# A change to a kernel

A Trainium2 kernel in raw Bass. Each change is traced through the code before it is run; then its result is given, and at the end why.

## The inputs

From the reference program:

~~~python
D_MODEL = 2048
BATCH = 1
SEQ = 512
DEPTH = 1
D_MIX = D_MODEL
WIDTH_A = D_MIX // 2
WIDTH_B = D_MIX - WIDTH_A
CHUNK = 128
HEADS_A = 8
DH_A = WIDTH_A // HEADS_A
HEADS_B = 16
DH_B = WIDTH_B // HEADS_B
Q_BLOCK = 128
EPS = 1e-6
SPLIT_SIZES = (WIDTH_A, WIDTH_A, WIDTH_A, WIDTH_B, WIDTH_B, WIDTH_B, WIDTH_B, HEADS_B)
D_IN = sum(SPLIT_SIZES)
DEPTH_2 = 2
GRID_W = 64
CTX_LEN = 256
GLA_HEADS = 4
GLA_DK = 256
GLA_DV = 256
GLA_KEY_W = GLA_HEADS * GLA_DK
GLA_VAL_W = GLA_HEADS * GLA_DV
GLA_GATE_RANK = 16
GLA_TAU = 16.0
GLA_CHUNK = 64
CONV_W = D_MODEL // 2
CONV_K = 3
POOL_W = D_MODEL
POOL_WINDOWS = (2, 4, 8, 16)
POOL_GROUP = POOL_W // len(POOL_WINDOWS)
E_SIZES = (GLA_KEY_W, GLA_VAL_W, GLA_GATE_RANK, GLA_GATE_RANK, GLA_KEY_W, GLA_VAL_W,
           CONV_W, CONV_W, CONV_W, CONV_W)
E_IN = sum(E_SIZES)
E_STATE_COLS = GLA_KEY_W + GLA_VAL_W + 2 * GLA_GATE_RANK
E_MIX = GLA_VAL_W + CONV_W
O_IN = 2 * POOL_W
LN_EPS = 1e-5
_drawn_inputs = setup_inputs
def setup_inputs(seed=0):
    out = dict(first_inputs(seed))
    for name, value in second_inputs(seed + 1).items():
        if name != "x":
            out[name + "_2"] = value
    return out
def setup_inputs(seed=0):
    import zlib
    import numpy as np
    out = dict(_drawn_inputs(seed))
    spreads = {}
    factors = {'b_ada': 4.917,
     'ln_v_b': 8.0,
     'ctx_2': 8.0,
     'c_ctx_2': 8.0,
     'b_ada_2': 6.424,
     'w_gate_f_2': 8.0,
     'b_gate_f_2': 8.0,
     'w_gate_b_2': 8.0,
     'b_gate_b_2': 8.0,
     'gla_norm_w_2': 47.913,
     'pool_scale_2': 46.305}
    for name, (base, spread) in spreads.items():
        noise = np.random.default_rng([zlib.crc32(name.encode()), seed]).standard_normal(out[name].shape)
        drawn = base * np.exp(spread * noise) if base else spread * noise
        out[name] = jnp.asarray(drawn.astype(out[name].dtype))
    for name, factor in factors.items():
        out[name] = (out[name] * factor).astype(out[name].dtype)
    return out
~~~

## The kernel

This version passes the check below. Parts that the changes do not touch are left out, as marked.

~~~python
import numpy as np
import concourse.bass as bass
from concourse import mybir
P = 128
D = 2048
S = 512
SC = 256
KT = D // P
GC = 512
NT = S // P
NTC = SC // P
EPS, LN_EPS = 1e-6, 1e-5
ALPHA = float(np.float32(4.0 ** 0.25))
TAU = 16.0
HEADS_A, HEADS_B, DH_B = 8, 16, 64
GLA_HEADS, DK = 4, 256
GRID_R, GRID_W = 8, 64
# ... lines 18 to 22 left out
def plan():
    g = []
    def add(name, w, col, n, mode, operand, kt=KT, tile0=0, tok=S, width=GC):
# ... lines 26 to 57 left out
    kc = 0
# ... lines 59 to 63 left out
    hosts = [("f", 0), ("q", 0), ("q", 1), ("k", 0), ("k", 1), ("v", 0), ("v", 1), ("gb", 0), ("gb", 1),
# ... lines 65 to 71 left out
GROUPS, FIRST, CHUNKS = plan()
DVE_EVAC = ("wo1", "wo2", "wo3", "xp", "pool")
N_START = 8
VEC = {}
# ... lines 76 to 86 left out
assert KT in [T_HEAD + sum(T_LEVEL[:n + 1]) for n in range(len(LEVELS))]
# ... lines 88 to 125 left out
TMP = 0
AT_X_TOK, AT_START, AT_WS_RAW = 0, 8192, 16384
AT_RSTD_X, AT_PARK = 6144, 6656
START_RING, SLABS, SLAB = 6, 4, 4
AT_VA, AT_K, AT_V, AT_WST, AT_BS, AT_F, AT_FQ = 2048, 6144, 10240, 14336, 15360, 16384, 16896
AT_NEGF, AT_LOGIT, AT_PT, AT_OTOK, AT_STAGE = 2048, 3072, 4096, 5120, 14336
ST_Q, ST_HIGH, ST_LOW = 0, 1, 2
# ... lines 133 to 138 left out
AT_RT, AT_WG, AT_VE, AT_ST, AT_VH, AT_G, AT_E, AT_M, AT_AM, AT_R, AT_QB = (
    2048, 2560, 3072, 7168, 8192, 9216, 10240, 11264, 13312, 15360, 15872)
AT_CONV, CONV_SLOTS = 3072, 7
AT_ROWS, AT_GATE = 2048, 4352
AT_OUT = 8704
ARENA = 17408
class Build:
# ... lines 146 to 157 left out
        self.acc = sb("acc", [P, 2, 2, GC])
# ... lines 159 to 164 left out
        self.small = sb("small", [P, 96])
# ... lines 166 to 168 left out
        self.stage = [nc.alloc_sbuf_tensor_at("stage_even", [P, 3, S], f32r, offset=acc_at),
                      nc.alloc_sbuf_tensor_at("stage_odd", [P, 3, S], f32r, offset=arena_at + 4 * AT_STAGE)]
        self.ps = nc.alloc_psum_tensor("ps", [P, 8, GC], f32)
# ... lines 172 to 187 left out
    def at(self, word, *shape):
        n = 1
        for k in shape:
            n *= k
        assert word + n <= ARENA, (word, shape)
        v = self.arena[:, word:word + n]
        if len(shape) == 2:
            v = v.rearrange("p (a b) -> p a b", a=shape[0])
        if len(shape) == 3:
            v = v.rearrange("p (a b c) -> p a b c", a=shape[0], b=shape[1])
        return v
    def sem(self, name):
        if name not in self.sems:
            self.sems[name] = self.nc.alloc_semaphore(name)
        return self.sems[name]
    def weight(self, g):
        name, _, part = g["w"].partition(".")
        w = self.A[name]
        w = w[0, int(part)] if part else w[0]
# ... lines 207 to 211 left out
    return (0, 1, 2, 3) if slab < SLABS - 1 else (0, 2, 1, 3)
def slab_input(B, slab):
    return B.at(TMP if slab % 2 else AT_VA, SLAB, S)
def ordinal(n):
# ... lines 216 to 221 stand in the diff
def sync_program(B, sp):
    A, sem, at = B.A, B.sem, B.at
    sp.dma_start(B.const[:, :], A["const"]).then_inc(sem("const_in"), 16)
    sp.dma_start(at(AT_X_TOK, NT, D), A["x"][0].rearrange("(n p) d -> p n d", p=P)).then_inc(sem("x_in"), 16)
# ... lines 226 to 238 left out
    c = GROUPS[FIRST["f"]]["part"] * GC
# ... lines 240 to 267 left out
    def modulation(n, m):
        part, o = GROUPS[n]["part"], ordinal(n)
# ... lines 270 to 279 left out
    def stream(n, middle=None):
        pairs = GROUPS[n]["kt"] // 2
        before = n and GROUPS[n - 1]["part"] is not None
# ... lines 283 to 315 left out
    def attention_turn(r, k):
        g = GROUPS[attention_first(k)]
        def f_row(q, h):
            sp.wait_ge(sem("logits"), r * 16 + (32 * k + 8 * q + 4 * h + 4))
# ... lines 320 to 388 left out
    for n, name in enumerate(names):
# ... lines 390 to 404 left out
        if name == "f":
            sp.wait_ge(sem("op_tile"), KT)
            sp.wait_ge(sem("va_used"), 4 * SLABS)
            for r, v in enumerate(("ln_v_g", "ln_v_b")):
                sp.dma_start(at(TMP, 2, 1024)[:, r, :], A[v].to_broadcast([P, 1024])).then_inc(sem("ln_rows_in"), 16)
# ... lines 410 to 429 left out
def gate_weights(B, sp, dst, cols, signal):
    for d, (w, b) in enumerate((("w_gate_f_2", "b_gate_f_2"), ("w_gate_b_2", "b_gate_b_2"))):
# ... lines 432 to 435 left out
def head_rows(h):
    own, other = (slice(DH_B * (x % 2), DH_B * (x % 2 + 1)) for x in (h, h + 1))
    return own, other
def head_source(B, h):
    own, _ = head_rows(h)
    return B.Y[own, 8 + h // 2, :], B.at(AT_K, 8, S)[own, h // 2, :]
def pool_program(B, pool):
    nc, sem, at = B.nc, B.sem, B.at
    pool.wait_ge(sem("acc_step"), 6)
    for b in range(4 * SLABS):
        g, kt = va_block(b)
        if b >= RAW:
            pool.wait_ge(sem("va_used"), b - RAW + 1)
        pool.dma_start(B.w_raw[:, b % RAW, :, :],
                       B.weight(GROUPS[g])[:, kt:kt + 2, GROUPS[g]["col"]:GROUPS[g]["col"] + GC])\
            .then_inc(B.va_in[b % RAW], 16)
    o = ordinal(FIRST["ua"])
    for h in range(HEADS_B):
        stage = B.stage[h % 2]
        own, _ = head_rows(h)
        q, k = head_source(B, h)
        if h == 0:
            pool.wait_ge(sem("part_summed"), o)
        elif h == 1:
# ... lines 460 to 463 left out
        nc.gpsimd.tensor_copy(stage[own, ST_Q, :], q)
        nc.gpsimd.tensor_copy(stage[own, ST_HIGH, :], k)
        nc.gpsimd.drain().then_inc(sem("stage_high"), 1)
        nc.gpsimd.tensor_tensor(stage[own, ST_LOW, :], k, stage[own, ST_HIGH, :].bitcast(mybir.dt.float32),
                                mybir.AluOpType.subtract)
# ... lines 469 to 475 left out
    nc.gpsimd.memset(B.small[0:1, 95:96], 0.0).then_inc(sem("gates_cleared"), 1)
# ... lines 477 to 481 left out
    nc.gpsimd.memset(B.small[0:1, 95:96], 0.0).then_inc(sem("gates_cleared"), 1)
def row_loads(B, act):
    A, sem = B.A, B.sem
# ... lines 485 to 511 left out
def scalar_program(B, act):
    nc, sem, at, ps, Y = B.nc, B.sem, B.at, B.ps, B.Y
    ACT = mybir.ActivationFunctionType
    f32 = mybir.dt.float32
    Act = nc.scalar.activation
    def high_tile(c, width):
# ... lines 518 to 520 left out
        if c >= RING:
            act.wait_ge(sem("w_used"), c - RING + 1)
        Act(B.w_hi[:, c % RING, 0:width], B.w_raw[:, raw, c % 2, 0:width], ACT.Copy).then_inc(sem("hi_done"), 1)
    def step(n, t):
        c, k, width = GROUPS[n]["kc"], GROUPS[n]["kt"], GROUPS[n]["width"]
        after = GROUPS[n + 1]["width"] if n + 1 < len(GROUPS) else 0
# ... lines 527 to 530 left out
    def ahead(n):
        c, k, width = GROUPS[n]["kc"], GROUPS[n]["kt"], GROUPS[n]["width"]
        after = GROUPS[n + 1]["width"] if n + 1 < len(GROUPS) else 0
        if k == KT and after == width and not early(n) and not split_behind(n, 0) \
                and GROUPS[n]["name"] not in ("wo1", "ck", "cv", "wo2", "wo3"):
            with act.Fori(0, 2) as r:
                for t in range(c + 4, c + 12):
# ... lines 538 to 540 left out
                    act.wait_ge(sem("w_used"), r * 8 + (t - RING + 1))
                    Act(B.w_hi[:, t % RING, 0:width], B.w_raw[:, raw, t % 2, 0:width],
                        ACT.Copy).then_inc(sem("hi_done"), 1)
# ... lines 544 to 552 left out
    def split_beside(n, t):
        g = GROUPS[n]
        for operand, k in split_behind(n, t):
            if g["name"] == "gb" and t in (0, 8):
                act.wait_ge(sem("tmp_free"), tmp_uses(n) + t // 8)
            if g["name"] == "egb" and t == 0:
                act.wait_ge(sem("tmp_free"), tmp_uses(n) + 1)
# ... lines 560 to 566 left out
    def high_operand(k):
        Act(B.op_hi[:, k, :], Y[:, k, :], ACT.Copy).then_inc(sem("op_high"), 1)
# ... lines 569 to 574 left out
    def conv_ahead(n):
        for t in range(KT):
            high_tile(GROUPS[n]["kc"] + 4 + t, GC)
            for j in range(8):
                if CONV_AT[j] == (GROUPS[n]["i"], t):
                    act.wait_ge(sem(f"conv_in_{j}"), 16)
                    x = at(AT_CONV, CONV_SLOTS, 4, S)[:, j % CONV_SLOTS, 3, :]
                    Act(x, x, ACT.Silu).then_inc(sem("conv_gate"), 1)
            split_beside(n, t)
    def split_hi(operand, src, tok=S, tiles=KT, ready=None):
        if operand:
            last = max(x["kc"] + x["kt"] for x in GROUPS if x["operand"] == operand - 1)
            act.wait_ge(sem("w_used"), last)
        for t in range(tiles):
            Act(B.op_hi[:, t, 0:tok], src(t), ACT.Copy).then_inc(sem("op_high"), 1)
            if 4 <= t < 4 + early(first_use(operand)):
                step(first_use(operand), t - 4)
    def context_operand(k):
        last_host = FIRST["wo1"] + (2 if k < 12 else 3)
        act.wait_ge(sem("part_taken"), ordinal(last_host))
# ... lines 595 to 597 left out
        act.wait_ge(sem("w_used"), GROUPS[FIRST["wo1"] + 3]["kc"] + k + 1)
        x = at(TMP, 4, S)[:, k % 4, 0:SC]
        Act(x, context_slot(ps, k), ACT.Identity, scale=B.mod[:, 160 + k:161 + k], bias=B.mod[:, 144 + k:145 + k])\
            .then_inc(sem("modulated"), 1)
        nc.scalar.drain()
        Act(B.op_hi[:, k, 0:SC], x, ACT.Copy).then_inc(sem("op_high"), 1)
# ... lines 604 to 608 left out
    def norm():
# ... lines 610 to 620 left out
        Act(r, r, ACT.Exp, scale=-0.5).then_inc(sem("deviation"), 1)
# ... lines 622 to 693 left out
        Act(r, r, ACT.Ln, bias=B.eps[:, 0:1])
        nc.scalar.drain()
        Act(r, r, ACT.Exp, scale=-0.5).then_inc(sem("deviation"), 1)
# ... lines 697 to 699 left out
    def normed_operand():
        n = first_use(5)
        act.wait_ge(sem("w_used"), GROUPS[n]["kc"])
        for t in range(KT):
# ... lines 704 to 709 left out
            Act(B.op_hi[:, t, :], x, ACT.Copy).then_inc(sem("op_high"), 1)
# ... lines 711 to 723 left out
    Act(B.vec[:, 0:48], B.vec[:, 0:48], ACT.Silu).then_inc(sem("vec_ready"), 1)
    for t in range(KT):
        act.wait_ge(sem("turned"), t + 1)
        Act(Y[:, t, :], ps[:, 1 + t % 4, :], ACT.Copy).then_inc(sem("x_turned"), 1)
    norm()
    for slab in range(SLABS):
        for t in range(SLAB):
            k = SLAB * slab + t
            act.wait_ge(sem("modulated"), k + 1)
            Act(B.op_hi[:, k, :], slab_input(B, slab)[:, t, :], ACT.Copy).then_inc(sem("op_high"), 1)
    for c in range(4):
        high_tile(c, GROUPS[FIRST["f"]]["width"])
    for n, g in enumerate(GROUPS):
# ... lines 737 to 746 left out
        if name == "va":
            va = at(AT_VA, NT, 1024)[:, :, i * GC:(i + 1) * GC]
            if i == 0:
                act.wait_ge(sem("va_used"), 4 * (SLABS - 1) + 2)
                Act(va, ps[:, 0:4, :], ACT.Gelu).then_inc(B.bank_free[0], 1)
            else:
# ... lines 753 to 755 left out
                Act(va[:, 3, :], at(AT_PARK, S), ACT.Gelu).then_inc(B.bank_free[1], 1)
# ... lines 757 to 761 left out
        bank = 4 * (n % 2)
        free = B.bank_free[n % 2]
        if name not in DVE_EVAC:
            act.wait_ge(sem("w_used"), g["kc"] + g["kt"])
        banks = ps[:, bank:bank + 4, :]
        if name == "f":
# ... lines 768 to 770 left out
            Act(f, ps[96:112, bank, :], ACT.Identity, bias=B.bf[96:112, :]).then_inc(free, 1)
# ... lines 772 to 776 left out
            Act(f2, f2, ACT.Ln, bias=1.0).then_inc(sem("f_log"), 1)
            act.wait_ge(sem("value_variance"), 1)
            Act(B.small[:, 0:4], B.small[:, 0:4], ACT.Sqrt).then_inc(sem("value_deviation"), 1)
        if name == "q":
            if i == 0:
                act.wait_ge(sem("spilled"), 16)
            Act(Y[:, 8 + 4 * i:12 + 4 * i, :], banks, ACT.Copy, scale=DH_B ** -0.5).then_inc(free, 1)
        if name == "k":
            Act(at(AT_K, 8, S)[:, 4 * i:4 * i + 4, :], banks, ACT.Copy).then_inc(free, 1)
        if name == "v":
            Act(at(AT_V, NT, 1024)[:, :, i * GC:(i + 1) * GC], banks, ACT.Copy).then_inc(free, 1)
# ... lines 788 to 791 left out
        if name in TMP_USERS:
            act.wait_ge(sem("tmp_free"), tmp_uses(n) + 1)
            Act(at(TMP, 4, S), banks, ACT.Silu).then_inc(sem("tmp_full"), 1)
# ... lines 795 to 800 left out
        if name == "cr":
            Act(B.arena[0:32, AT_RC:AT_RC + SC], ps[0:32, bank, 0:SC], ACT.Copy).then_inc(free, 1)
        if name == "ck":
            Act(at(AT_KC, NTC, 1024)[:, :, i * GC:(i + 1) * GC], ps[:, bank:bank + 2, :], ACT.Copy).then_inc(free, 1)
        if name == "cv":
            Act(at(AT_VC, NTC, 1024)[:, :, i * GC:(i + 1) * GC], ps[:, bank:bank + 2, :], ACT.Copy).then_inc(free, 1)
            if i == 1:
                from_mod(3)
        if name == "r":
            act.wait_ge(sem("gates_cleared"), 2)
            Act(B.arena[0:32, AT_RT:AT_RT + S], ps[0:32, bank, :], ACT.Copy).then_inc(free, 1)
        if name == "ek":
            act.wait_ge(sem("spilled"), 80)
            Act(Y[:, 4 * i:4 * i + 4, :], banks, ACT.Copy).then_inc(free, 1)
        if name == "eq":
            Act(Y[:, 8 + 4 * i:12 + 4 * i, :], banks, ACT.Copy, scale=DK ** -0.5).then_inc(free, 1)
        if name == "ev":
            Act(at(AT_VE, NT, 1024)[:, :, i * GC:(i + 1) * GC], banks, ACT.Copy).then_inc(free, 1)
        if name == "gt":
            Act(at(AT_GATE, KT, S)[:, 4 * i:4 * i + 4, :], banks, ACT.Silu).then_inc(free, 1)
# ... lines 821 to 851 left out
UNITS = NT * HEADS_B
def attention_scalar(B, act):
    nc, sem, at, ps, Y = B.nc, B.sem, B.at, B.ps, B.Y
    ACT = mybir.ActivationFunctionType
    Act = nc.scalar.activation
    logit, p_t = at(AT_LOGIT, 2, S), at(AT_PT, 2, S)
    kc = GROUPS[FIRST["ua"]]["kc"]
    act.sem_inc(sem("p_taken"), 1)
    act.sem_inc(sem("gate_left"), 4)
    made = 4
    def high_to(tiles):
        nonlocal made
        while made < tiles:
            c = kc + made
            if c % 2 == 0:
                act.wait_ge(B.w_in[c // 2 % RAW], 16 * (c // (2 * RAW) + 1))
# ... lines 868 to 873 stand in the diff
    def stage_high(h):
        if h == 0:
            act.wait_ge(sem("part_summed"), ordinal(FIRST["ua"]))
        elif h == 1:
            act.wait_ge(sem("mixing"), HEADS_A)
            act.wait_ge(sem("mixed"), HEADS_A)
        else:
            act.wait_ge(sem("scores"), 4 * (h - 1) + 1)
        _, other = head_rows(h)
        _, k = head_source(B, h)
        Act(B.stage[h % 2][other, ST_HIGH, :], k, ACT.Copy).then_inc(sem("stage_other_high"), 1)
    stage_high(0)
# ... lines 886 to 912 stand in the diff
        nc.scalar.drain().then_inc(B.bank_free[n], 2)
def level_buffer(B, n):
    return B.at(TMP if n % 2 else AT_M, 4, S).rearrange("p (w a) s -> p w a s", w=2)
def gla_scalar(B, act):
    nc, sem, at, ps, Y = B.nc, B.sem, B.at, B.ps, B.Y
    ACT = mybir.ActivationFunctionType
    Act = nc.scalar.activation
    M, tmp, G, E = at(AT_M, 2, 2, S), at(TMP, 4, S), at(AT_G, 2, S), at(AT_E, 2, S)
    am = at(AT_AM, NT, S)
    tot = B.small[:, 0:16]
    first = FIRST["beside"]
    kc = GROUPS[first]["kc"]
# ... lines 925 to 927 left out
    act.wait_ge(sem("part_tile"), KT * ordinal(first))
    with act.Fori(0, GLA_HEADS) as i:
        made = 4
        def high_to(tiles):
            nonlocal made
            while made < tiles:
# ... lines 934 to 936 left out
                act.wait_ge(sem("w_used"), i * 32 + (c - RING + 1))
                Act(B.w_hi[:, c % RING, :], B.w_raw[:, c // 2 % RAW, c % 2, :], ACT.Copy).then_inc(sem("hi_done"), 1)
                made += 1
        def leave(k):
            act.wait_ge(sem("w_used"), i * 32 + (kc + KT * (k + 1)))
            act.wait_ge(sem("beside_stored"), i * 32 + 16 * (k + 1))
            out = B.a_raw[:, :, :, :].rearrange("p a b c -> p (a b) c")
            for b in range(4):
                Act(out[:, b, :], ps[:, b, :], ACT.Copy).then_inc(sem("beside_left"), 1)
# ... lines 946 to 949 left out
        Act(M[:, 1, :, :], Y[:, bass.ds(i * 2 + 8, 2), :], ACT.Copy).then_inc(sem("head_staged"), 1)
# ... lines 951 to 954 left out
        Act(tmp, tmp, ACT.Exp, scale=-1.0)
        high_to(6)
        nc.scalar.drain()
        for d in range(2):
            Act(tmp[:, 2 * d:2 * d + 2, :], tmp[:, 2 * d:2 * d + 2, :], ACT.Ln, bias=1.0).then_inc(sem("g_log"), 1)
        high_to(9)
        act.wait_ge(sem("totals"), i + 1)
        Act(B.small[:, 16:32], tot, ACT.Exp, scale=1.0 / TAU).then_inc(sem("block_decays"), 1)
        for n in range(len(LEVELS)):
            act.wait_ge(sem("distances"), i * len(LEVELS) + n + 1)
            x = level_buffer(B, n).rearrange("p w a s -> p (w a s)")
            Act(x, x, ACT.Exp, scale=1.0 / TAU).then_inc(sem("decays"), 1)
# ... lines 967 to 974 left out
        Act(tmp[:, 0:2, :], tmp[:, 0:2, :], ACT.Exp, scale=-1.0 / TAU)
        Act(tmp[:, 2:4, :], E, ACT.Exp, scale=1.0 / TAU).then_inc(sem("cross_decays"), 1)
        high_to(32)
        act.wait_ge(sem("cross_scores"), i + 1)
        for j in range(NT):
            if j:
                last = Act(am[:, j, 0:P * j], ps[:, 4 + j, 0:P * j], ACT.Copy)
            if j < NT - 1:
                last = Act(am[:, j, P * (j + 1):S], ps[:, 4 + j, P * (j + 1):S], ACT.Copy)
# ... lines 984 to 992 left out
        Act(at(AT_R, 1, S), at(AT_R, 1, S), ACT.Exp, scale=-0.5).then_inc(sem("o_deviation"), 1)
        high_to(36)
    nc.scalar.drain().then_inc(B.bank_free[(FIRST["egb"] - 1) % 2], GLA_HEADS + 1)
    nc.scalar.drain().then_inc(B.bank_free[FIRST["egb"] % 2], GLA_HEADS)
def tensor_program(B, pe):
    nc, sem, at, ps, Y = B.nc, B.sem, B.at, B.ps, B.Y
    f32 = mybir.dt.float32
# ... lines 1000 to 1007 stand in the diff
        return last
    def block_products(g, n, slot, t, low, taken=None):
        block, quarter = divmod(t, 4)
        if taken is not None:
            pe.wait_ge(sem("part_taken"), taken)
# ... lines 1013 to 1022 left out
    def tile_products(g, n, slot, t, low, taken=None, left=None):
        operand_low = KT * g["operand"] + g["tile0"] + t + 1
        bank = 4 * (n % 2)
# ... lines 1026 to 1028 left out
        if g["mode"] == "T":
            w, tok = g["width"], g["tok"]
            blocks = [(j, min(P, w - j * P)) for j in range((w + P - 1) // P)]
            for j, m in blocks:
# ... lines 1033 to 1036 left out
                if j == 3 and taken is not None:
                    pe.wait_ge(sem("part_taken"), taken)
# ... lines 1039 to 1047 left out
        else:
            for j in range(g["tok"] // P):
                if j == 3 and taken is not None:
                    pe.wait_ge(sem("part_taken"), taken)
# ... lines 1052 to 1060 left out
    def group(n, r=None):
# ... lines 1062 to 1065 left out
        elif n >= 2:
# ... lines 1067 to 1069 left out
        pending = n >= 2 and GROUPS[n - 2]["part"] is not None
        taken = c(ordinal(n - 1), 2) if pending else None
        hook = n >= 1 and GROUPS[n - 1]["part"] is not None
        if g["name"] in ("ek", "r") and n in (FIRST["ek"], FIRST["r"]):
            pe.wait_ge(sem("states_out"), 1 + (n == FIRST["r"]))
        for t in range(g["kt"]):
            pe.wait_ge(sem("hi_done"), c(g["kc"] + t + 1, 32))
            if by_blocks(g):
                pe.wait_ge(sem("op_tile"), KT * (g["operand"] + 1))
                block_products(g, n, (g["kc"] + t) % RING, t, g["kc"] + t + 1, taken if t == 12 else None)\
                    .then_inc(sem("w_used"), 1)
                last_sums(g["name"] == "wo3", t)
            else:
                pe.wait_ge(sem("op_high"), KT * g["operand"] + g["tile0"] + t + 1)
                tile_products(g, n, (g["kc"] + t) % RING, t, c(g["kc"] + t + 1, 32), taken if t == 0 else None)\
                    .then_inc(sem("w_used"), 1)
            if g["name"] in ("wo2", "wo3") and g["i"] == 1 and t == SHIFT_AT:
                pe.wait_ge(sem("shift_added"), ("wo2", "wo3").index(g["name"]) + 1)
# ... lines 1088 to 1099 stand in the diff
        if t == 11:
            pe.wait_ge(B.bank_free[(n - 1) % 2], (n - 1) // 2 + 1)
            pe.wait_ge(sem("squares_added"), 3 * k + 3)
            mm(ps[:, bank, :], B.ones, at(AT_SUM, S), start=True, stop=False)
            mm(ps[:, bank + 1, :], B.ones, at(AT_QSUM, S), start=True, stop=False)
        for b in {12: (0,), 13: (1,), 14: (2,), 15: (3,)}.get(t, ()):
            pe.wait_ge(sem("centred"), 7 * k + 4 + b)
            last = mm(ps[:, bank, :], B.ones, Y[:, 12 + b, :], start=False, stop=b == 3)
# ... lines 1108 to 1110 left out
            last = mm(ps[:, bank + 1, :], B.ones, at(AT_SQ, 4, S)[:, b, :], start=False, stop=b == 3)
# ... lines 1112 to 1120 left out
    def context_logits(d):
        if d == 0:
            pe.wait_ge(B.bank_free[FIRST["cr"] % 2], FIRST["cr"] // 2 + 1)
            pe.wait_ge(sem("part_taken"), ordinal(FIRST["cr"]))
# ... lines 1125 to 1147 left out
    def context_states(half):
# ... lines 1149 to 1152 left out
        else:
            pe.wait_ge(sem("ctx_keys"), 2)
            pe.wait_ge(sem("ctx_decays"), 2)
            pe.wait_ge(sem("part_taken"), ordinal(FIRST["cv"]))
# ... lines 1157 to 1206 left out
        last = turn(ps[:, 0, r * P:r * P + k], rows[0:k, r, :], k)
# ... lines 1208 to 1218 left out
        last = turn(ps[:, 5 + h // 4, h % 4 * P:(h % 4 + 1) * P], at(AT_WS_RAW, HEADS_A, P)[:, h, :])
    last.then_inc(sem("ws_turned"), 1)
    norm_squares()
    def reduce_slab(slab):
# ... lines 1223 to 1227 left out
        reduce_parts(slab % 2, ps[:, 7, :]).then_inc(sem("start_summed"), 1)
    def value_product(slab, b, k, j):
# ... lines 1230 to 1232 left out
        own = g == 1 and j == 3
# ... lines 1234 to 1262 left out
    mixer_tensor(B, pe, reduce_parts)
# ... lines 1264 to 1267 left out
    group(F["cr"])
# ... lines 1269 to 1271 left out
    group(F["r"])
    group(F["r"] + 1)
    run(F["eq"], 1)
    run(F["ev"], 1)
# ... lines 1276 to 1282 stand in the diff
    run(F["wo2"] + 2, 1)
    run(F["xp"], 1)
    run(F["xp"] + 2, 1)
    run(F["gt"], 1)
# ... lines 1287 to 1290 left out
    for j in range(4):
        pe.wait_ge(sem("scaled"), 4 * 2 + j + 1)
        for t in range(NT):
# ... lines 1294 to 1296 left out
            for q in range(4):
                last = turn(ps[:, OUT_BANK + k % 4, q * P:(q + 1) * P], Y[:, 4 * j + q, t * P:(t + 1) * P])
            last.then_inc(sem("out_turned"), 1)
def mixer_tensor(B, pe, reduce_parts):
    nc, sem, at, ps, Y = B.nc, B.sem, B.at, B.ps, B.Y
# ... lines 1302 to 1304 left out
    o = ordinal(FIRST["v"] + 2)
    pe.wait_ge(sem("part_taken"), o - 1)
    pe.wait_ge(sem("part_tile"), KT * o)
    reduce_parts((o - 1) % 2, ps[:, 7, :]).then_inc(sem("part_summed"), 1)
# ... lines 1309 to 1318 left out
    pe.sem_inc(sem("pv"), 2)
    pe.sem_inc(sem("p_turned"), 2)
    pe.sem_inc(sem("o_turned"), 2)
def attention_tensor(B, pe, tile_products):
    nc, sem, at, ps, Y = B.nc, B.sem, B.at, B.ps, B.Y
    mm = nc.tensor.matmul
    v = at(AT_V, NT, 1024)
    logit, p_t, o_tok = at(AT_LOGIT, 2, S), at(AT_PT, 2, S), at(AT_OTOK, 2, NT, P)
    kc = GROUPS[FIRST["ua"]]["kc"]
    def tile(s):
        turn, t = divmod(s, KT)
        pe.wait_ge(sem("hi_done"), kc + s + 1)
        def left(bank):
            pe.wait_ge(sem("gate_left"), 4 * turn + bank + 1)
        tile_products(GROUPS[FIRST["ua"] + turn], 0, (kc + s) % RING, t, kc + s + 1, left=left if t == 0 else None)\
            .then_inc(sem("w_used"), 1)
# ... lines 1335 to 1339 left out
    for s in range(UNITS + 2):
        outputs = (s - 11) // 8 if s >= 11 and s % 8 == 3 else None
        if s < UNITS:
            half, b = s // 4 % 2, s % 4
            pe.wait_ge(sem("score_slots"), s + 1)
# ... lines 1345 to 1351 stand in the diff
            mm(ps[:, 4 + s % 2, 0:P * (b + 1)], queries, low, start=False, stop=True).then_inc(sem("scores"), 1)
        if s >= 2:
            u = s - 2
            pe.wait_ge(sem("p_taken"), u + 2)
            pe.wait_ge(sem("o_scaled"), u + 2)
            head = u // 4
            for c in range(u % 4 + 1):
                last = mm(ps[:, 7, DH_B * (u % 2):DH_B * (u % 2 + 1)], p_t[:, u % 2, c * P:(c + 1) * P],
                          v[:, c, DH_B * head:DH_B * (head + 1)], start=c == 0, stop=c == u % 4)
            last.then_inc(sem("pv"), 1)
        if outputs is not None:
            turn_outputs(outputs)
            if s < UNITS:
                tile(s)
        if 1 <= s < UNITS + 1:
            u = s - 1
            pe.wait_ge(sem("probs"), u + 1)
            pe.wait_ge(sem("p_taken"), u + 1)
            if outputs is not None:
                pe.wait_ge(sem("o_taken"), outputs + 1)
            for c in range(u % 4 + 1):
                last = nc.tensor.transpose(ps[:, 6, c * P:(c + 1) * P], logit[:, u % 2, c * P:(c + 1) * P], B.ident)
            last.then_inc(sem("p_turned"), 1)
        if s < UNITS and outputs is None:
            tile(s)
    turn_outputs(HEADS_B // 2 - 1)
    pe.wait_ge(sem("o_taken"), HEADS_B // 2)
def gla_tensor(B, pe, tile_products):
    nc, sem, at, ps = B.nc, B.sem, B.at, B.ps
# ... lines 1381 to 1387 left out
    kc = GROUPS[FIRST["beside"]]["kc"]
    with pe.Fori(0, GLA_HEADS) as i:
        used = 0
        def tiles(count):
            nonlocal used
            for _ in range(count):
# ... lines 1394 to 1396 left out
                def left(bank):
                    pe.wait_ge(sem("beside_left"), i * 8 + (4 * k + bank + 1))
                tile_products(g, 0, (kc + used) % RING, t, i * 32 + (kc + used + 1), left=left if t == 0 else None)\
                    .then_inc(sem("w_used"), 1)
# ... lines 1401 to 1404 left out
        pe.wait_ge(sem("part_taken"), ordinal(FIRST["beside"]))
# ... lines 1406 to 1466 left out
def vector_program(B, dve):
    nc, sem, at, ps, Y = B.nc, B.sem, B.at, B.ps, B.Y
    ALU, AX = mybir.AluOpType, mybir.AxisListType
    f32 = mybir.dt.float32
    V = nc.vector
    def low_tile(c, width):
        dve.wait_ge(sem("hi_done"), c + 1)
        if c >= RING:
            dve.wait_ge(sem("w_used"), c - RING + 1)
        V.tensor_tensor(B.w_lo[:, c % RING, 0:width], B.w_raw[:, c // 2 % RAW, c % 2, 0:width],
                        B.w_hi[:, c % RING, 0:width].bitcast(f32), ALU.subtract).then_inc(sem("lo_done"), 1)
    def part_tile(n, t):
        part, o = GROUPS[n]["part"], ordinal(n)
        vectors = [(VEC["c"] if part < 12 else VEC["c2"])] + ([VEC["cc"]] if ctx_part(part) else [])
# ... lines 1481 to 1489 left out
        for v, first in enumerate(vectors):
            col = B.vec[:, first + t:first + t + 1]
            sums = B.acc[:, o % 2, v, :]
# ... lines 1493 to 1497 left out
    def step(n, t):
        g = GROUPS[n]
        after = GROUPS[n + 1]["width"] if n + 1 < len(GROUPS) else 0
        hosts = g["part"] is not None and g["name"] != "f"
# ... lines 1502 to 1504 left out
            low_tile(g["kc"] + 4 + t, g["width"])
        elif after:
            low_tile(g["kc"] + 4 + t, after)
# ... lines 1508 to 1513 left out
    def begun(n):
        return POOL_STEPS if n and GROUPS[n - 1]["name"] == "xp" else early(n)
    def ahead(n):
        g = GROUPS[n]
        c, k, width, part = g["kc"], g["kt"], g["width"], g["part"]
        after = GROUPS[n + 1]["width"] if n + 1 < len(GROUPS) else 0
        before = GROUPS[n - 1]["part"] if n else None
        if k == KT and after == width and not begun(n) and part is None and before is None and g["name"] != "egb" \
                and not split_behind(n, 0) and g["name"] not in ("ck", "cv", "wo3"):
            with dve.Fori(0, 2) as r:
                for t in range(8):
                    x = c + 4 + t
                    dve.wait_ge(sem("hi_done"), r * 8 + (x + 1))
                    dve.wait_ge(sem("w_used"), r * 8 + (x - RING + 1))
                    V.tensor_tensor(B.w_lo[:, x % RING, 0:width], B.w_raw[:, x // 2 % RAW, x % 2, 0:width],
                                    B.w_hi[:, x % RING, 0:width].bitcast(f32), ALU.subtract).then_inc(sem("lo_done"), 1)
        else:
            for t in range(begun(n), k):
                step(n, t)
                split_beside(n, t)
# ... lines 1534 to 1540 stand in the diff
        dve.wait_ge(sem("conv_gate"), j + 1)
        x = at(AT_CONV, CONV_SLOTS, 4, S)[:, j % CONV_SLOTS, :, :]
        u, v = (x[:, k, :].rearrange("p (r w) -> p r w", w=GRID_W) for k in (1, 2))
        tap = [B.vec[:, VEC["conv"] + 8 * k + j:VEC["conv"] + 8 * k + j + 1] for k in range(3)]
        V.tensor_tensor(x[:, 1, :], x[:, 1, :], x[:, 2, :], ALU.mult)
# ... lines 1546 to 1549 left out
        V.scalar_tensor_tensor(out=v[:, :, 1:], in0=u[:, :, :-1], scalar=tap[0], in1=v[:, :, 1:],
                               op0=ALU.mult, op1=ALU.add)
        V.drain()
        V.scalar_tensor_tensor(out=v[:, :, :-1], in0=u[:, :, 1:], scalar=tap[2], in1=v[:, :, :-1],
                               op0=ALU.mult, op1=ALU.add)
# ... lines 1555 to 1565 stand in the diff
        if part % 12 // 4 == 1:
            V.drain()
            V.tensor_scalar(B.mod[:, col:col + 4], B.mod[:, col:col + 4], 1.0, None, ALU.add)
    def split_lo(t, src, tok=S, signal=True):
        V.tensor_tensor(B.op_lo[:, t, 0:tok], src, B.op_hi[:, t, 0:tok].bitcast(f32), ALU.subtract)\
# ... lines 1571 to 1573 left out
    def modulate(operand, shift, scale, src, tok=S, ready=None):
        if operand:
            dve.wait_ge(sem("w_used"), last_use(operand - 1))
        buf = at(TMP, 4, S)
# ... lines 1578 to 1616 left out
    def add_tiles(sums, x, first=False):
# ... lines 1618 to 1628 left out
    def statistics_beside(n, t):
# ... lines 1630 to 1658 left out
        if by_blocks(g) and t in (6, 8, 12):
            block = (6, 8, 12).index(t)
            dve.wait_ge(sem("w_used"), g["kc"] + 4 * block + 4)
            V.drain()
            stream_added(n, block)
    def statistics(k):
        n = FIRST[("wo2", "wo3")[k]] + 3
        bank = 4 * ((n + 1) % 2)
# ... lines 1667 to 1673 left out
        V.scalar_tensor_tensor(out=r, in0=ps[:, bank + 1, :], scalar=1.0 / D, in1=msq,
                               op0=ALU.mult, op1=ALU.subtract).then_inc(sem("variance"), 1)
# ... lines 1676 to 1678 left out
    def norm_tiles(first, count):
# ... lines 1680 to 1683 left out
        V.drain().then_inc(sem("tile_normed"), count)
# ... lines 1685 to 1725 left out
    def context_beside(n, t):
# ... lines 1727 to 1729 left out
        if place == ("cr", 0, 6):
            m = n - 1
            dve.wait_ge(sem("w_used"), GROUPS[m]["kc"] + KT)
# ... lines 1733 to 1762 left out
    def accumulate(n):
        slab, kt = divmod(n, KT)
        sums = B.acc[:, slab % 2, :, :].rearrange("p v c -> p (v c)")
# ... lines 1766 to 1774 left out
    def slab_columns(slab):
        dve.wait_ge(sem("start_summed"), slab + 1)
        k = SLAB * slab
        bias = B.vec[:, VEC["b_ada"]:VEC["b_ada"] + 32].rearrange("p (v c) -> p v c", v=2)[:, :, k:k + SLAB]
# ... lines 1779 to 1781 left out
        V.scalar_tensor_tensor(out=B.mod[:, 16 + k:16 + k + SLAB], in0=B.mod[:, 16 + k:16 + k + SLAB], scalar=1.0,
                               in1=B.vec[:, VEC["norm_g"] + k:VEC["norm_g"] + k + SLAB], op0=ALU.add, op1=ALU.mult)
# ... lines 1784 to 1857 left out
    for n, g in enumerate(GROUPS):
# ... lines 1859 to 1872 left out
        bank = 4 * (n % 2)
        free = B.bank_free[n % 2]
        banks = ps[:, bank:bank + 4, :]
        if name in DVE_EVAC and n != FIRST["cr"] - 1:
            dve.wait_ge(sem("w_used"), g["kc"] + g["kt"])
            V.drain()
        va = at(AT_VA, NT, 1024)
        if name == "f":
# ... lines 1881 to 1891 left out
            V.tensor_scalar(B.small[:, 0:4], mv[:, :, 1], EPS, None, ALU.add).then_inc(sem("value_variance"), 1)
# ... lines 1893 to 1919 left out
        if name == "v" and i == 1:
# ... lines 1921 to 1929 left out
            V.drain().then_inc(sem("logits"), 8)
            V.drain().then_inc(sem("tmp_free"), 1)
        if name in TMP_USERS:
            dve.wait_ge(sem("tmp_full"), tmp_uses(n) + 1)
            if name == "gb" and i == 0:
                dve.wait_ge(sem("o_taken"), HEADS_B // 2)
            t = 4 * i + (8 if name == "gb" else 0)
            V.drain()
            V.tensor_tensor(Y[:, t:t + 4, :], Y[:, t:t + 4, :], at(TMP, 4, S), ALU.mult).then_inc(sem("tmp_free"), 1)
# ... lines 1939 to 1977 left out
        if name == "pool":
# ... lines 1979 to 1982 left out
            for t in range(4):
                f = 4 * i + t
                last = V.scalar_tensor_tensor(out=Y[:, f, :], in0=ps[:, bank + t, :],
                                              scalar=B.vec[:, VEC["pool_s"] + f:VEC["pool_s"] + f + 1],
                                              in1=at(AT_GATE, KT, S)[:, f, :], op0=ALU.mult, op1=ALU.mult)
            last.then_inc(free, 1)
# ... lines 1989 to 2003 stand in the diff
    V = nc.vector
    logit, neg_f, f_col, o_tok = at(AT_LOGIT, 2, S), at(AT_NEGF, 2, S), at(AT_FQ, NT, HEADS_B), at(AT_OTOK, 2, NT, P)
    kc = GROUPS[FIRST["ua"]]["kc"]
    dve.wait_ge(sem("f_cols_in"), 64)
# ... lines 2008 to 2010 left out
    def low_to(tiles):
        nonlocal made
        while made < tiles:
            c = kc + made
            dve.wait_ge(sem("hi_done"), c + 1)
            dve.wait_ge(sem("w_used"), c - RING + 1)
            V.tensor_tensor(B.w_lo[:, c % RING, :], B.w_raw[:, c // 2 % RAW, c % 2, :],
                            B.w_hi[:, c % RING, :].bitcast(mybir.dt.float32), ALU.subtract)\
                .then_inc(sem("lo_done"), 1)
            made += 1
    def gated(turn):
        i = turn % 2
        dve.wait_ge(sem("tmp_full"), turn + 1)
        V.drain()
        V.tensor_tensor(Y[:, 4 * i:4 * i + 4, :], Y[:, 4 * i:4 * i + 4, :], at(TMP, 4, S), ALU.mult)
        V.drain().then_inc(sem("tmp_free"), 1)
    for u in range(UNITS + 2):
        if u < UNITS:
# ... lines 2029 to 2033 left out
            dve.wait_ge(sem("p_turned"), u + 1)
            L = logit[:, u % 2, 0:w]
            V.scalar_tensor_tensor(out=L, in0=neg_f[:, h % 2, 0:w], scalar=f_col[:, b, h:h + 1],
                                   in1=ps[:, 4 + u % 2, 0:w], op0=ALU.subtract, op1=ALU.add)\
                .then_inc(sem("score_slots"), 1)
            V.drain()
            diag = logit[:, u % 2, w - P:w]
            V.tensor_tensor(diag, diag, B.causal, ALU.add)
            V.drain()
            V.tensor_reduce(B.small[:, 8 + u % 2:9 + u % 2], L, AX.X, ALU.max, negate=True)\
                .then_inc(sem("logits"), 1)
        if u >= 2:
            o = u - 2
            x = o % 16
            dve.wait_ge(sem("probs"), o + 1)
            V.reciprocal(B.small[:, 32 + x:33 + x], B.small[:, 16 + x:17 + x])
            V.drain()
            dve.wait_ge(sem("pv"), o + 3)
            if o % 8 == 0:
                dve.wait_ge(sem("o_turned"), o // 8 + 1)
            V.tensor_scalar(o_tok[:, o // 8 % 2, o % 4, DH_B * (o // 4 % 2):DH_B * (o // 4 % 2 + 1)],
# ... lines 2055 to 2063 stand in the diff
    nc, sem, at, ps, Y = B.nc, B.sem, B.at, B.ps, B.Y
    ALU = mybir.AluOpType
    V = nc.vector
    M, tmp, G, E = at(AT_M, 2, 2, S), at(TMP, 4, S), at(AT_G, 2, S), at(AT_E, 2, S)
    am = at(AT_AM, NT * NT, P)
    am_diag = am[:, 0:NT * NT:NT + 1, :]
    tot = B.small[:, 0:16]
    dec = B.small[:, 16:32].rearrange("p (d a b) -> p d a b", d=2, a=2)
    cum = B.small[:, 32:48].rearrange("p (d a b) -> p d a b", d=2, a=2)
    t8 = lambda x: x.rearrange("p a (b t) -> p (a b) t", t=P)
    kc = GROUPS[FIRST["beside"]]["kc"]
    dve.sem_inc(sem("heads_done"), 1)
    with dve.Fori(0, GLA_HEADS) as i:
        made = 4
        def low_to(tiles):
            nonlocal made
            while made < tiles:
                c = kc + made
                dve.wait_ge(sem("hi_done"), i * 32 + (c + 1))
                dve.wait_ge(sem("w_used"), i * 32 + (c - RING + 1))
                V.tensor_tensor(B.w_lo[:, c % RING, :], B.w_raw[:, c // 2 % RAW, c % 2, :],
                                B.w_hi[:, c % RING, :].bitcast(mybir.dt.float32), ALU.subtract)\
# ... lines 2086 to 2091 left out
        V.scalar_tensor_tensor(out=tmp[:, 0:2, :], in0=ps[:, 4:6, :], scalar=0.0, in1=tmp[:, 0:2, :],
                               op0=ALU.min, op1=ALU.subtract).then_inc(sem("logits_read"), 1)
# ... lines 2094 to 2098 left out
        V.scalar_tensor_tensor(out=tmp[:, 2:4, :], in0=ps[:, 6:8, :], scalar=0.0, in1=tmp[:, 2:4, :],
                               op0=ALU.min, op1=ALU.subtract)
# ... lines 2101 to 2111 left out
        sums = at(AT_G, 2, 2, S)
# ... lines 2113 to 2155 left out
        V.tensor_tensor(t8(tmp[:, 0:2, :]), t8(E), ends(1), ALU.subtract).then_inc(sem("block_distances"), 1)
# ... lines 2157 to 2194 left out
def pool_vector(B, dve, i, banks, free, step):
    nc, sem, at, Y = B.nc, B.sem, B.at, B.Y
    ALU = mybir.AluOpType
    V = nc.vector
# ... lines 2199 to 2202 left out
    sums = at(AT_ROWS, 4, (GRID_R + 1) * GRID_W).rearrange("p a (r w) -> p a r w", w=GRID_W)
# ... lines 2204 to 2221 left out
        last = V.scalar_tensor_tensor(out=out[:, :, r, :], in0=out[:, :, r, :], scalar=1.0 / (b - a),
                                      in1=g[:, :, r, :], op0=ALU.mult, op1=ALU.subtract)
# ... lines 2224 to 2227 left out
    B = Build(nc, A, out)
# ... lines 2229 to 2275 left out
~~~

## The check

Each version is built for the chip and then run in the instruction-level simulator with its race detector on. The run must end, and the outputs must be finite and agree with the reference within bounds. A version can fail by a data race, a semaphore race, a deadlock, NaN or inf, wrong values, a read of memory that it has not written, or a refusal by the build. The simulator fills memory that was never written with NaN and refuses most reads of bytes that still belong to an earlier tile.

## Change 1, to the kernel above

~~~diff
--- before.py
+++ after.py
@@ -216,6 +216,9 @@
     return sum(x["part"] is not None for x in GROUPS[:n])
 def ctx_part(part):
     return 12 <= part < 20
+def halves_before(o):
+    hosts = [n for n, x in enumerate(GROUPS) if x["part"] is not None][:o]
+    return sum(ctx_part(GROUPS[n]["part"]) and n + 1 != FIRST["ua"] for n in hosts)
 TMP_USERS = ("ua", "ga", "gb", "egb")
 def tmp_uses(n):
     return sum(x["name"] in TMP_USERS for x in GROUPS[:n])
@@ -868,6 +871,25 @@
             act.wait_ge(sem("w_used"), c - RING + 1)
             Act(B.w_hi[:, c % RING, :], B.w_raw[:, c // 2 % RAW, c % 2, :], ACT.Copy).then_inc(sem("hi_done"), 1)
             made += 1
+    def exponents(u):
+        w = P * (u % 4 + 1)
+        act.wait_ge(sem("logits"), u + 9)
+        Act(logit[:, u % 2, 0:w], logit[:, u % 2, 0:w], ACT.Exp, bias=B.small[:, 8 + u % 2:9 + u % 2],
+            accum_out=B.small[:, 16 + u % 16:17 + u % 16]).then_inc(sem("probs"), 1)
+    def taken(u):
+        w = P * (u % 4 + 1)
+        act.wait_ge(sem("p_turned"), u + 3)
+        act.wait_ge(sem("pv"), u + 1)
+        Act(p_t[:, u % 2, 0:w], ps[:, 6, 0:w], ACT.Copy).then_inc(sem("p_taken"), 1)
+    def left(turn):
+        act.wait_ge(sem("w_used"), kc + KT * (turn + 1))
+        act.wait_ge(sem("tmp_free"), turn + 1)
+        for b in range(4):
+            Act(at(TMP, 4, S)[:, b, :], ps[:, b, :], ACT.Copy).then_inc(sem("gate_left"), 1)
+    def activated(turn):
+        nc.scalar.drain()
+        Act(at(TMP, 4, S), at(TMP, 4, S), ACT.Silu if turn >= 2 else ACT.Gelu)
+        nc.scalar.drain().then_inc(sem("tmp_full"), 1)
     def pair_out(q):
         act.wait_ge(sem("o_turned"), q + 3)
         Act(Y[:, 8 + q, :], ps[:, 6, :], ACT.Copy).then_inc(sem("o_taken"), 1)
@@ -886,27 +908,21 @@
     for u in range(UNITS + 1):
         if u % 4 == STAGE_AT and u // 4 + 1 < HEADS_B:
             stage_high(u // 4 + 1)
-        if u < UNITS:
-            w = P * (u % 4 + 1)
-            act.wait_ge(sem("logits"), u + 9)
-            Act(logit[:, u % 2, 0:w], logit[:, u % 2, 0:w], ACT.Exp, bias=B.small[:, 8 + u % 2:9 + u % 2],
-                accum_out=B.small[:, 16 + u % 16:17 + u % 16]).then_inc(sem("probs"), 1)
-        if u >= 11 and u % 8 == 3:
-            pair_out((u - 11) // 8)
-        if u >= 1:
-            w = P * ((u - 1) % 4 + 1)
-            act.wait_ge(sem("p_turned"), u + 2)
-            act.wait_ge(sem("pv"), u)
-            Act(p_t[:, (u - 1) % 2, 0:w], ps[:, 6, 0:w], ACT.Copy).then_inc(sem("p_taken"), 1)
+        outputs = (u - 11) // 8 if u >= 11 and u % 8 == 3 else None
+        if outputs is not None:
+            exponents(u)
+            pair_out(outputs)
+            taken(u - 1)
+        else:
+            if u >= 1:
+                taken(u - 1)
+            if u < UNITS:
+                exponents(u)
         high_to(min(u + 3, UNITS + 4))
+        if u >= 16 and u % 16 == 0:
+            activated(u // 16 - 1)
         if u % 16 == 15:
-            turn = u // 16
-            act.wait_ge(sem("w_used"), kc + KT * (turn + 1))
-            act.wait_ge(sem("tmp_free"), turn + 1)
-            for b in range(4):
-                Act(at(TMP, 4, S)[:, b, :], ps[:, b, :], ACT.Silu if turn >= 2 else ACT.Gelu)\
-                    .then_inc(sem("gate_left"), 1)
-            nc.scalar.drain().then_inc(sem("tmp_full"), 1)
+            left(u // 16)
     high_to(UNITS + 4)
     pair_out(HEADS_B // 2 - 1)
     for n in range(2):
@@ -1000,8 +1016,12 @@
     mm = nc.tensor.matmul
     def turn(out, src, rows=P):
         return nc.tensor.transpose(out, src, B.ident[0:rows, 0:rows])
-    def reduce_parts(parity, out, vectors=2):
-        for v in range(vectors):
+    def turn_part(parity, v, bank):
+        for j in range(4):
+            last = turn(bank[:, j * P:(j + 1) * P], B.acc[:, parity, v, j * P:(j + 1) * P])
+        return last
+    def reduce_parts(parity, out):
+        for v in range(2):
             for j in range(4):
                 last = mm(out[:, 4 * v + j:4 * v + j + 1], B.acc[:, parity, v, j * P:(j + 1) * P], B.ones[:, 0:1],
                           start=True, stop=True)
@@ -1088,12 +1108,14 @@
                 mm(ps[:, 4 * ((n + 1) % 2) + 2, :], B.ones, at(AT_SUM, S), start=True, stop=True)\
                     .then_inc(sem("shift_summed"), 1)
             context_beside(n, t)
+            if hook and t == 10 and ctx_part(GROUPS[n - 1]["part"]):
+                pe.wait_ge(sem("part_half"), halves_before(ordinal(n)))
+                turn_part((ordinal(n) - 1) % 2, 1, ps[:, 4 * ((n + 1) % 2) + 3, :]).then_inc(sem("part_summed"), 1)
             if hook and t == (11 if g["name"] == "cr" else 5):
                 o = ordinal(n)
                 pe.wait_ge(sem("part_tile"), c(KT * o, 2 * KT))
                 pe.wait_ge(B.bank_free[(n - 1) % 2], c((n - 1) // 2 + 1, 1))
-                reduce_parts((o - 1) % 2, ps[:, 4 * ((n + 1) % 2) + 3, :],
-                             2 if ctx_part(GROUPS[n - 1]["part"]) else 1).then_inc(sem("part_summed"), 1)
+                turn_part((o - 1) % 2, 0, ps[:, 4 * ((n + 1) % 2) + 3, :]).then_inc(sem("part_summed"), 1)
     def last_sums(k, t):
         n = FIRST[("wo2", "wo3")[k]] + 3
         bank = 4 * ((n + 1) % 2)
@@ -1276,7 +1298,7 @@
     o = ordinal(F["beside"])
     pe.wait_ge(sem("part_taken"), o - 1)
     pe.wait_ge(sem("part_tile"), KT * o)
-    reduce_parts((o - 1) % 2, ps[:, 7, :], 1).then_inc(sem("part_summed"), 1)
+    turn_part((o - 1) % 2, 0, ps[:, 7, :]).then_inc(sem("part_summed"), 1)
     gla_tensor(B, pe, tile_products)
     run(F["egb"], 1)
     run(F["wo2"], 1)
@@ -1345,7 +1367,7 @@
             if b == 0:
                 pe.wait_ge(sem("stage_other_high"), s // 4 + 1)
                 pe.wait_ge(sem("stage_own_low"), s // 4 + 1)
-                pe.wait_ge(sem("stage_other_low"), s // 4 + 1)
+                pe.wait_ge(sem("stage_other_low"), 2 * (s // 4 + 1))
             queries = B.stage[half][:, ST_Q, b * P:(b + 1) * P]
             high, low = (B.stage[half][:, k, 0:P * (b + 1)] for k in (ST_HIGH, ST_LOW))
             mm(ps[:, 4 + s % 2, 0:P * (b + 1)], queries, high, start=True, stop=False)
@@ -1534,7 +1556,9 @@
                 statistics_beside(n, t)
                 stream_statistics(n, t)
                 context_beside(n, t)
-                if before is not None and t == (13 if g["name"] == "cr" else max(7, begun(n))):
+                if before is not None and ctx_part(before) and t == max(7, begun(n)):
+                    take_half(before, ps[:, 4 * ((n + 1) % 2) + 3, :], ordinal(n))
+                if before is not None and t == (13 if g["name"] == "cr" or ctx_part(before) else max(7, begun(n))):
                     take_part(before, ps[:, 4 * ((n + 1) % 2) + 3, :], ordinal(n))
     def conv_tile(j):
         dve.wait_ge(sem(f"conv_in_{j}"), 16)
@@ -1555,11 +1579,27 @@
         V.drain()
         V.tensor_tensor(Y[:, 8 + j, :], x[:, 2, :], x[:, 0, :], ALU.mult).then_inc(sem("conv_done"), 1)
     def take_part(part, bank, count):
-        dve.wait_ge(sem("part_summed"), count)
-        put_part(part, bank[:, 0:4], 4 * part)
-        if ctx_part(part):
+        if count == ordinal(FIRST["ua"]):
+            dve.wait_ge(sem("part_summed"), count + halves_before(count))
+            put_part(part, bank[:, 0:4], 4 * part)
             put_part(part, bank[:, 4:8], 144 + 4 * (part - 12))
+        elif ctx_part(part):
+            dve.wait_ge(sem("part_summed"), count + halves_before(count))
+            put_part(part, row_sums(bank), 144 + 4 * (part - 12))
+        else:
+            dve.wait_ge(sem("part_summed"), count + halves_before(count))
+            put_part(part, row_sums(bank), 4 * part)
         V.drain().then_inc(sem("part_taken"), 1)
+    def take_half(part, bank, count):
+        dve.wait_ge(sem("part_summed"), count + halves_before(count) - 1)
+        sums = row_sums(bank)
+        V.drain().then_inc(sem("part_half"), 1)
+        put_part(part, sums, 4 * part)
+    def row_sums(bank):
+        sums = B.small[:, 88:92]
+        V.tensor_reduce(sums, bank.rearrange("p (j q) -> p j q", q=P), AX.X, ALU.add)
+        V.drain()
+        return sums
     def put_part(part, sums, col):
         bias = B.vec[:, VEC["b_ada"] + 4 * part:VEC["b_ada"] + 4 * part + 4]
         V.tensor_tensor(B.mod[:, col:col + 4], sums, bias, ALU.add)
@@ -1989,15 +2029,14 @@
             if i == 3:
                 last_tiles(7)
 STAGE_AT = 1
-def stage_low(B, dve, h):
+def stage_low(B, dve, h, parts=(0, 1)):
     dve.wait_ge(B.sem("stage_high"), h + 1)
     own, other = head_rows(h)
     q, k = head_source(B, h)
-    for part, x, high in ((ST_Q, q, ST_Q), (ST_LOW, k, ST_HIGH)):
-        last = B.nc.vector.tensor_tensor(B.stage[h % 2][other, part, :], x,
-                                         B.stage[h % 2][own, high, :].bitcast(mybir.dt.float32),
-                                         mybir.AluOpType.subtract)
-    last.then_inc(B.sem("stage_other_low"), 1)
+    for part, x, high in [((ST_Q, q, ST_Q), (ST_LOW, k, ST_HIGH))[n] for n in parts]:
+        B.nc.vector.tensor_tensor(B.stage[h % 2][other, part, :], x,
+                                  B.stage[h % 2][own, high, :].bitcast(mybir.dt.float32),
+                                  mybir.AluOpType.subtract).then_inc(B.sem("stage_other_low"), 1)
 def attention_vector(B, dve):
     nc, sem, at, ps, Y = B.nc, B.sem, B.at, B.ps, B.Y
     ALU, AX = mybir.AluOpType, mybir.AxisListType
@@ -2055,9 +2094,9 @@
                             ps[:, 7, DH_B * (o % 2):DH_B * (o % 2 + 1)],
                             B.small[:, 32 + x:33 + x], None, ALU.mult).then_inc(sem("o_scaled"), 1)
         low_to(min(u + 3, UNITS + 4))
-        if u % 4 == STAGE_AT and u // 4 + 1 < HEADS_B:
-            stage_low(B, dve, u // 4 + 1)
-        if u >= 16 and u % 16 == 1:
+        if STAGE_AT <= u % 4 <= STAGE_AT + 1 and u // 4 + 1 < HEADS_B:
+            stage_low(B, dve, u // 4 + 1, (u % 4 - STAGE_AT,))
+        if u >= 16 and u % 16 == 3 or u == UNITS + 1:
             gated(u // 16 - 1)
     low_to(UNITS + 4)
 def gla_vector(B, dve):
~~~

### Trace

1. The hunks, in diff order.
   - `halves_before(o)` is new: it counts hosts with context parts among the first `o`, leaving out the host just before `ua`.
   - ScalarE attention is recut into `exponents`, `taken`, `left` and `activated`. It touches `logit`, `p_t`, PSUM 0-3 and 6, TMP, `gate_left` and `tmp_full`.
   - PE gains `turn_part`, which fills a bank with four 128x128 transposes of `acc`. `reduce_parts` always takes two vectors.
   - `group` adds a turn at t == 10, a wait on `part_half`, and one more `part_summed` increment.
   - The `beside` reduction becomes a turn.
   - The PE wait on `stage_other_low` doubles.
   - DVE gains `take_half`, `row_sums` on `small[:, 88:92]`, and waits on `count + halves_before(count)`.
   - `stage_low` is split in two, and `gated` moves to u = 19, 35, 51, 65.

2. ScalarE order at u = 1, 11 and 64.
   - `taken(0)` waits `p_turned` >= 3. PE preloads 2 and adds 1 after transposing unit 0, which needs `probs` >= 1 from `exponents(0)`. It is satisfiable.
   - At u = 11 the order is `exponents(11)`, `pair_out(0)`, `taken(10)`. PE at s = 11 turns outputs and waits `o_taken` >= 1 before it transposes unit 10, so the orders agree.
   - At u = 64 `taken(63)` runs, without `exponents` or `pair_out`.
   - Reuse of `p_t[:, u % 2]` waits `pv` >= u + 1. With the preload of 2 that is the product of unit u - 2. No cycle appears.

3. Can the delayed activation collide on TMP?
   - `left(0)` at u = 15 waits `w_used` >= kc + 16 and copies the banks. `gate_left` goes from 4 to 8, which tile 16 needs.
   - `activated(0)` at u = 16 drains, activates in place, and drains into `tmp_full`. DVE's `gated(0)` at u = 19 waits for 1, then raises `tmp_free` for `left(1)` at u = 31.
   - The last trips are `left(3)` at 63, `activated(3)` at 64 and `gated(3)` at 65, since 65 // 16 - 1 = 3. The chain closes through `tmp_full` and `tmp_free`.

4. The stage split.
   - Each head now adds two to `stage_other_low`, and PE waits `2 * (s // 4 + 1)`. Head 1 gets its parts at DVE u = 1 and 2, before PE needs them at s = 4. Head 15 gets its parts at u = 57 and 58, before s = 60.
   - The default `parts=(0, 1)` supplies two for a whole call. The initial head 0 call lies in omitted lines.
   - The increments come from one engine in order, so the doubled count stands for both parts.

5. The new operands.
   - `turn_part` reads fp32 `acc` in SBUF and writes 4 x 128 x 4 = 2048 bytes, exactly one PSUM bank, which the Trainium skill's PSUM page allows.
   - `row_sums` reads that bank on VectorE and writes fp32 SBUF with a drain before use. Both are legal.

6. The part counts. Which hosts have two increments?
   - Context columns are `160 + k`, so for k < 12 the scales end with part 18. `context_operand` waits for the part hosted by `wo1` + 1 there, and by `wo1` + 2 for part 19.
   - Counting back over the visible host list (f, q0, q1, k0, k1, v0, v1, gb0, gb1, then wo1) gives f = 8, q0 = 9, q1 = 10, k0 = 11, k1 = 12, v0 = 13, v1 = 14, gb0 = 15, gb1 = 16. The start computes parts 0-7, which agrees.
   - The part hosted by `wo1` + 3 is 20, outside the context range, so the cr case has no reversed t = 10 and t = 11 turns.
   - For k1: count = 5, halves = 1. The half waits `part_summed` >= 5 and the full take waits 6. For v0: count = 6, halves = 2, waits 7 and 8. For v1: count = 7, halves still 2, wait 9. PE supplies 5, 6, 7, 8, 9 in that order. The DVE waits match.

7. Can the second turn overwrite a bank being reduced? `take_half` reduces into `small`, drains, then increments `part_half`. PE waits `halves_before(ordinal(n))` before the t = 10 transposes. The next group's bank 3 waits `part_taken`. The half itself is ordered. Whether ScalarE's omitted context schedule tolerates the take at t = 13 instead of t = 7 cannot be decided from the printed lines.

8. Every other reader of `part_summed` needs the new scale. Pool has `o = ordinal(FIRST["ua"])`, then for h == 0 `pool.wait_ge(sem("part_summed"), o)`. ScalarE's `stage_high(0)` has `act.wait_ge(sem("part_summed"), ordinal(FIRST["ua"]))`. Neither is in the diff, and both still wait for 7.
   - Formerly 7 meant that `mixer_tensor` had finished `reduce_parts` for v1.
   - Now 7 is reached by the first turn of v0's part, at t = 5 of group v1. The v1 reduction raises it to 9.

9. What did that wait protect? `stage_even` is allocated with `offset=acc_at`, in the very bytes of `acc`.
   - It holds 3 x 512 = 1536 words per partition; `acc` holds 2 x 2 x 512 = 2048. ST_Q covers `acc[:, 0, 0]`, ST_HIGH covers `acc[:, 0, 1]`, ST_LOW covers `acc[:, 1, 0]`.
   - v1 has ordinal 6, parity 0, so `part_tile` on DVE accumulates into `acc[:, 0, :, :]` through group v1. v0's sums occupy `acc[:, 1, :, :]`, and the t = 10 turn still reads their second vector.
   - Pool, released at 7, writes partitions 0-63 of `stage[0]` by `tensor_copy` from q and k, and then ST_LOW.

10. Does another Pool wait close this? Before the head loop stand only `acc_step` >= 6 and the `va_used` waits, all belonging to the earlier slabs and va. The h == 0 branch has no other wait. DVE's `part_tile` of v1 and PE's `reduce_parts` reading `acc[:, 0, v, ...]` wait for nothing from Pool. So Pool's write has no order against DVE's accumulation or PE's read. The Trainium skill's overview page says that engines run in parallel and synchronise only through semaphores. ScalarE's first stage write is later in its program, but its wait no longer covers the v1 reduction either.

11. The attention recut, bank handoff and stage split close by count. The two stale waits do not: Pool's leaves writes to `stage_even` unordered with accesses to `acc`. The sums could also become wrong, but the race detector should meet the conflicting accesses first. The forecast is a data race in `acc` / `stage_even` around group v1.

Verdict before the run: it fails with a data race (chance of passing: 4 in 100).

### Result

The version read memory that it had not written, or went out of bounds.

~~~text
RuntimeError: Attempt to read data for sbuf tensor acc (id: 13) accessed memory that's potentially conflicting with
  - stage_even_49 (line 169, 
~~~

## Trying a fix

Steps 8 to 10 found this fault. `stage_even`, allocated at line 169, overlays `acc`, and the refused access is a read of `acc` (id 13); the message is cut before its other lines. Both stale waits of 7 become 9, on Pool and on ScalarE.

~~~diff
--- before.py
+++ after.py
@@ -459,5 +459,5 @@
         q, k = head_source(B, h)
         if h == 0:
-            pool.wait_ge(sem("part_summed"), o)
+            pool.wait_ge(sem("part_summed"), o + halves_before(o))
         elif h == 1:
             pool.wait_ge(sem("mixing"), HEADS_A)
@@ -896,5 +896,5 @@
     def stage_high(h):
         if h == 0:
-            act.wait_ge(sem("part_summed"), ordinal(FIRST["ua"]))
+            act.wait_ge(sem("part_summed"), ordinal(FIRST["ua"]) + halves_before(ordinal(FIRST["ua"])))
         elif h == 1:
             act.wait_ge(sem("mixing"), HEADS_A)
~~~

`halves_before(7)` is 2, so both waits ask for 9, which only the `reduce_parts` call in `mixer_tensor` supplies, after the last accumulation into and read of `acc`. That call waits for nothing from the head staging, so no deadlock follows. The remaining risks are a left-out reader of `part_summed`, a left-out use of `small[:, 88:92]`, and the later take at t == 13. They weigh less than the closed counts. Chance of passing: 82 in 100.

The patched version passed the check.

The pass, in the simulator and not on a chip, confirms that the two waits close the fault and that the forecast's remaining risks did not fail the check. The patch cures the fault: it makes both waits cover the `v1` reduction again, as before the change, adds no wait beyond them, and gives up no part of the change. No run tested either wait alone, so the pass does not show which one the failure turned on. The reduction that brings the count to 9 follows the last accumulation into `acc` before head 0 is staged, not the last in the kernel: later hosts such as `gb` accumulate into `acc` again.

## Why change 1 failed

The check refuses most reads of bytes that belong to another tensor, and `offset=acc_at` gives `stage_even` the bytes of `acc`. Before the change each host added one `part_summed`, so 7 meant that the `v1` reduction was over.

The results on a chip could be wrong too: the overview page says engines are ordered only by semaphores, so the sums in partitions 0-63 can be overwritten. Not run on a chip.

The trace in hindsight. Steps 8 to 10 reached the real cause, and a recount confirms them: 7 hosts, 2 halves, 9 in all, parity 0 for `v1`.

The false step is 11, "the race detector should meet the conflicting accesses first". It assumed an order between two checks without testing it. The check's own text says that the simulator refuses most reads of bytes that still belong to an earlier tile. Once Pool's early copy takes the shared bytes, `acc` reads are still to come, such as `reduce_parts((o - 1) % 2, ps[:, 7, :])`. That made a refused read of `acc` a candidate for the first failure, beside the forecast data race.

Step 9 had already named the alias, but the trace treated it only as missing order.

To carry over. When a change adds increments to a semaphore, recompute every wait on it in all engine programs, including those outside the diff. If the stale wait guards two tensors allocated over the same bytes, expect the simulator's ownership check to be a candidate for the first failure, beside the race detector.
